# A change to a kernel

A Trainium2 kernel in raw Bass. Each change is traced through the code before it is run; then its result is given, and at the end why.

## The inputs

From the reference program:

~~~python
D_MODEL = 1024
BATCH = 1
SEQ = 1024
DEPTH = 2
N_MIXERS = 2
EPS = 1e-6
A_HEADS = 8
A_HEAD_DIM = D_MODEL // A_HEADS
A_KEY_DIM = A_HEADS * A_HEAD_DIM
A_VAL_DIM = A_HEADS * A_HEAD_DIM
A_QKV_DIM = 2 * A_KEY_DIM + A_VAL_DIM
A_IN_DIM = A_QKV_DIM + A_VAL_DIM + 2 * A_HEADS
CONV_WIDTH = 4
CHUNK = 64
B_HEADS = 8
B_HEAD_DIM = D_MODEL // B_HEADS
B_WIDTH = B_HEADS * B_HEAD_DIM
B_IN_DIM = 4 * B_WIDTH
Q_BLOCK = 128
N_A_LAYERS = (DEPTH + 1) // 2
N_B_LAYERS = DEPTH // 2
kernel_name = 'hybrid_gated_deltanet_stick_breaking'
_drawn_inputs = setup_inputs
def setup_inputs(seed: int = 0) -> dict:
    key = jax.random.key(seed)
    ks = jax.random.split(key, 14)
    f32 = jnp.float32
    x = jax.random.normal(ks[0], (BATCH, SEQ, D_MODEL), f32)
    norm_w = 1.0 + 0.02 * jax.random.normal(ks[1], (DEPTH, D_MODEL), f32)
    a_w_in = jax.random.normal(ks[2], (N_A_LAYERS, D_MODEL, A_IN_DIM), f32) * D_MODEL ** -0.5
    a_conv_w = jax.random.normal(ks[3], (N_A_LAYERS, CONV_WIDTH, A_QKV_DIM), f32) * CONV_WIDTH ** -0.5
    a_a_log = jnp.log(jax.random.uniform(ks[4], (N_A_LAYERS, A_HEADS), f32, 1.0, 16.0))
    dt = jnp.exp(jax.random.uniform(ks[5], (N_A_LAYERS, A_HEADS), f32, np.log(1e-3), np.log(1e-1)))
    a_dt_bias = dt + jnp.log(-jnp.expm1(-dt))
    a_o_norm = 1.0 + 0.02 * jax.random.normal(ks[6], (N_A_LAYERS, A_HEAD_DIM), f32)
    a_w_out = jax.random.normal(ks[7], (N_A_LAYERS, A_VAL_DIM, D_MODEL), f32) * A_VAL_DIM ** -0.5
    b_w_in = jax.random.normal(ks[8], (N_B_LAYERS, D_MODEL, B_IN_DIM), f32) * D_MODEL ** -0.5
    b_w_out = jax.random.normal(ks[9], (N_B_LAYERS, B_WIDTH, D_MODEL), f32) * B_WIDTH ** -0.5
    final_norm_w = 1.0 + 0.02 * jax.random.normal(ks[10], (D_MODEL,), f32)
    return {'x': x, 'norm_w': norm_w, 'a_w_in': a_w_in, 'a_conv_w': a_conv_w, 'a_a_log': a_a_log,
            'a_dt_bias': a_dt_bias, 'a_o_norm': a_o_norm, 'a_w_out': a_w_out,
            'b_w_in': b_w_in, 'b_w_out': b_w_out, 'final_norm_w': final_norm_w}
def setup_inputs(seed=0):
    import zlib
    import numpy as np
    out = dict(_drawn_inputs(seed))
    spreads = {}
    factors = {}
    for name, (base, spread) in spreads.items():
        noise = np.random.default_rng([zlib.crc32(name.encode()), seed]).standard_normal(out[name].shape)
        drawn = base * np.exp(spread * noise) if base else spread * noise
        out[name] = __import__('jax').numpy.asarray(drawn.astype(out[name].dtype))
    for name, factor in factors.items():
        out[name] = (out[name] * factor).astype(out[name].dtype)
    return out
~~~

## The kernel

This version passes the check below. Parts that the changes do not touch are left out, as marked.

~~~python
# ... lines 1 to 5 stand in the diff
ACT = mybir.ActivationFunctionType
F32 = mybir.dt.float32
F32R = mybir.dt.float32r
P = 128
D = 1024
T = 1024
KB = D // P
NC = T // P
H = 8
HALF = 512
MMS = 3 * KB
EPS = 1e-6
SMALL = 16
BLOCKS = P // SMALL
FIRST_LEVEL = 4
LEVELS = 4
SIDE = P // 2
BIG = 1e30
LN_EXP = "natural_log_exp_and_others"
# ... lines 25 to 46 left out
    def __init__(self, handle, per, credit=0):
        self.handle, self.per, self.credit = handle, per, credit
    def wait(self, eng, rnd, n):
        eng.wait_ge(self.handle, (rnd + self.credit) * self.per + n)
def build(nc, x, norm_w, a_w_in, a_conv_w, a_a_log, a_dt_bias, a_o_norm, a_w_out,
          b_w_in, b_w_out, final_norm_w, out):
    V, A, G, PE = nc.vector, nc.scalar, nc.gpsimd, nc.tensor
# ... lines 54 to 62 left out
    with ExitStack() as ctx:
        def sb(name, shape, dt=F32, stack=ctx):
            return stack.enter_context(nc.sbuf_tensor(name, shape, dt))
        def sem(name):
            return ctx.enter_context(nc.semaphore(name))
        psum = ctx.enter_context(nc.psum_tensor("psum", [P, 8, HALF], F32))
# ... lines 69 to 77 left out
        b_g = sb("b_g", [P, T], stack=qkvg_mem)
        qkvg_mem.close()
        home = sb("home", [P, HOME, T])
        w_raw = sb("w_raw", [P, 2, KB, P])
        w_hi = sb("w_hi", [P, 2, KB, P], F32R)
        w_lo = sb("w_lo", [P, 2, KB, P], F32R)
# ... lines 84 to 90 stand in the diff
        NORM_COL, ONORM_COL = 96, 120
        late_mem = ExitStack()
        late = sb("late", [P, KB - HOME, T], stack=late_mem)
# ... lines 94 to 108 left out
        delta_mem = ExitStack()
        def sd(name, shape):
            return sb(name, shape, stack=delta_mem)
        conv = late
        kT = sd("kT", [P, 2, NC, P])
        qT = sd("qT", [P, 2, NC, P])
        decT = sd("decT", [P, 2, NC, P])
# ... lines 116 to 118 left out
        low_mem = ExitStack()
        dec = sb("dec", [P, NC, P], stack=low_mem)
        low_mem.close()
        sq_lo_k = sb("sq_lo_k", [P, T], F32R, delta_mem)
        sums_mem = ExitStack()
        sumT = sb("sumT", [P, 2, NC, P], F32R, sums_mem)
# ... lines 125 to 140 stand in the diff
        row_a = sd("row_a", [P, 3, H])
        g_parts = sb("g_parts", [P, 2, H, NC], F32R, delta_mem)
        rhs = sd("rhs", [P, P])
        v_new = sd("v_new", [P, P])
        state = sd("state", [P, 2, P])
        ones_r = sb("ones_r", [P, P], F32R, delta_mem)
        upto = sd("upto", [P, P])
        after = sb("after", [P, P], F32R, delta_mem)
# ... lines 149 to 157 left out
        def flat(t):
            return t.rearrange("p a b -> p (a b)")
        def flat4(t):
# ... lines 161 to 171 stand in the diff
        def sa(name, shape):
            return sb(name, shape, stack=attn_mem)
        soft = sa("soft", [P, 2, T])
        stick = sa("stick", [P, 2, T])
        aT = sa("aT", [P, 2, NC, P])
        b_raw = sa("b_raw", [P, 4, T])
# ... lines 178 to 190 left out
        b12 = o_row[:, :, :].rearrange("p a (c t) -> p (a c) t", t=HALF)
        attn_mem.close()
        def sig(name, per, credit=0):
# ... lines 194 to 200 stand in the diff
        u_hi_done, u_lo_done = sem("u_hi_done"), sem("u_lo_done")
        res_out, late_in = sem("res_out"), sem("late_in")
        o_out, o_back = [sem(f"o_out{i}") for i in range(2)], [sem(f"o_back{i}") for i in range(H - 1)]
        b_out, bo_hi, bo_lo = [sem(f"b_out{i}") for i in range(2)], sem("bo_hi"), sem("bo_lo")
        oa_hi, oa_lo, ol_hi, ol_lo = sem("oa_hi"), sem("oa_lo"), sem("ol_hi"), sem("ol_lo")
        out_done = [sem(f"out_done{i}") for i in range(4)]
        consts, consts_d, consts_a = sem("consts"), sem("consts_d"), sem("consts_a")
# ... lines 208 to 219 left out
        b12_done, col_done, t_made, ub_hi = sem("b12_done"), sem("col_done"), sem("t_made"), sem("ub_hi")
        ub_lo_dve, ub_lo_pool = sem("ub_lo_dve"), sem("ub_lo_pool")
        pair_in = [sem(f"pair_in{i}") for i in range(2)]
        s_made, s_hi, s_lo = sem("s_made"), sem("s_hi"), sem("s_lo")
        pair_ready, pair_act, pair_dve = sem("pair_ready"), sem("pair_act"), sem("pair_dve")
        convs = sig("convs", 12)
# ... lines 226 to 238 stand in the diff
        gram_ready = sig("gram_ready", 4)
        gram_done = sig("gram_done", 4)
        qg_done = sig("qg_done", 1)
        tok_ready = sig("tok_ready", 4)
        tok_done = sig("tok_done", 4)
        lb_done = [sig(f"lb_done{g}", LEVELS) for g in range(2)]
# ... lines 245 to 247 left out
        INV_MM = 3 * LEVELS - 3
        INV_EV = 4 * LEVELS - 4
        inv_mm = [sig(f"inv_mm{g}", INV_MM) for g in range(2)]
# ... lines 251 to 259 left out
        state_done = sig("state_done", NC - 1)
# ... lines 261 to 266 stand in the diff
        on_done = sig("on_done", 2)
        og_done = sig("og_done", 2)
# ... lines 269 to 297 left out
        TAIL = [("out", cb) for cb in range(KB)] + [("again", cb) for cb in range(2, KB)]
# ... lines 299 to 522 left out
        SECOND_BANKS = (3, 5)
# ... lines 524 to 599 left out
        def half_range(half):
            return slice(half * HALF, (half + 1) * HALF)
# ... lines 602 to 609 left out
        Q_BLOCKS = list(range(NC - 1, -1, -1))
# ... lines 611 to 617 left out
        def banks(n):
            return psum[:, n:n + 2, :].rearrange("p a b -> p (a b)")
# ... lines 620 to 627 stand in the diff
        GATE_RAW = 5
        @block.sync
        def _(sp):
            sp.wait_ge(consts_d, 1)
            sp.dma_start(rows[0:NORM_COL, :], a_conv_w[0].rearrange("w (b c) -> (w b) c", c=P)
                         ).then_inc(par_in, 16)
# ... lines 634 to 649 left out
            load_w(sp, ("k", 0), of_a(("k", 0)))
# ... lines 651 to 658 stand in the diff
                sp.wait_ge(oa_lo, 2 * t + half + 1)
                sp.dma_start(o_rows[t, :, :, half_range(half)], o_part_a[:, :, :].bitcast(F32)).then_inc(o_out[half], 16)
# ... lines 661 to 677 left out
            for k in range(EARLY):
                sp.wait_ge(u_free, k + 1)
                for i, part in enumerate((u_hi, u_lo)):
                    sp.dma_start(part[:, k, :].bitcast(F32), o_rows[k, :, i]).then_inc(o_back[k], 16)
# ... lines 682 to 688 stand in the diff
                load_next(("early", cb))
            for i in range(2):
                load_w(sp, ("last", i), wao_v[:, EARLY:H, i * HALF:(i + 1) * HALF])
# ... lines 692 to 743 left out
            for key in TAIL[6:KB]:
# ... lines 745 to 751 stand in the diff
# ... lines 752 to 914 left out
        def _(act):
# ... lines 916 to 920 left out
            def input_hi(name, j):
# ... lines 922 to 928 left out
                elif name == "b12":
                    src = b12[:, j]
                    act.wait_ge(b12_done, j + 1)
                else:
                    act.wait_ge(t_made, T_ORDER.index((name, j)) + 1)
                    if name == "p4":
                        src = b12[:, j]
                        act.wait_ge(pair_ready, 4)
                A.activation(dst, src, ACT.Copy, scale=scale).then_inc(ub_hi, 1)
            def scaled_b12(j):
                A.activation(b12[:, j], xT(j)[:, half_range(1)], ACT.Copy,
                             scale=cols[:, NORM_COL + KB + j:NORM_COL + KB + j + 1]).then_inc(b12_done, 1)
# ... lines 941 to 978 left out
            act.wait_ge(consts_d, 4)
            for half in range(2):
                take("gate", half, gate_T[:, half_range(half)])
# ... lines 982 to 984 left out
# ... lines 985 to 991 stand in the diff
            act.wait_ge(gate_act, 3)
            A.activation(gtmp[:, 2], gtmp[:, 2], ACT.Exp, scale=-1.0).then_inc(gate_act, 1)
            act.wait_ge(gate_act, 4)
            A.activation(gtmp[:, 2], gtmp[:, 2], ACT.Ln, bias=1.0).then_inc(gate_act, 1)
            act.wait_ge(gate_dve, GATE_RAW)
            A.activation(g_parts[:, 0], graw[:, :, :], ACT.Copy).then_inc(graw_hi, 1)
            act.wait_ge(gate_pe, 4)
            gsum = [psum[:, 4, 64 * i:64 * i + 64].rearrange("p (h n) -> p h n", h=H) for i in range(3)]
            A.activation(gtmp[:, 0].rearrange("p n h -> p (n h)").rearrange("p (h n) -> p h n", h=H),
# ... lines 1001 to 1019 stand in the diff
            def silu_vz(t):
                if t + 1 < H:
                    convs.wait(act, t + 1, 12)
                    A.activation(conv[:, 2], conv[:, 2], ACT.Silu).then_inc(silu_v.handle, 1)
                if t >= 0:
                    act.wait_ge(proj_taken, FIRST["z", t] + 2)
                    if t > 0:
                        og_done.wait(act, t - 1, 2)
                    A.activation(z_s[:, :], raw[:, 1 if t < H - 1 else 0, 3:], ACT.Silu).then_inc(silu_z.handle, 1)
# ... lines 1029 to 1035 stand in the diff
            def square_o(t, half):
                o_ready.wait(act, t, half + 1)
                if half == 1:
                    on_done.wait(act, t, 1)
# ... lines 1040 to 1045 stand in the diff
                             ).then_inc(ol_hi, 1)
            def stored_hi(t, half):
                og_done.wait(act, t, half + 1)
                if half == 1:
                    act.wait_ge(o_out[0], 16 * (t + 1))
                elif t > 0:
                    act.wait_ge(o_out[1], 16 * t)
                A.activation(o_part_a[:, 0], o_gated[:, :], ACT.Copy).then_inc(oa_hi, 1)
            def recur(t, s):
                n = s // 3
                if s % 3 == 1:
                    vn_ready.wait(act, t, n + 1)
# ... lines 1058 to 1063 stand in the diff
                    square_o(t, 1)
# ... lines 1065 to 1081 stand in the diff
                    norm_done.wait(act, h, 1)
                    args_ready.wait(act, h, 3)
                    A.activation(flat(dec), banks(4), ACT.Copy).then_inc(dec_ready.handle, 1)
                if s == LEVEL_AT[1] - 1:
                    qg_done.wait(act, h, 1)
                for l in range(1, LEVELS):
# ... lines 1088 to 1098 left out
                    if s == LEVEL_AT[l]:
                        for g in range(2):
                            inv_mm[g].wait(act, h, 3 * l - 1)
                            if l == 1 and g == 0:
                                cross_zero.wait(act, h, 1)
                            for i in range(2):
                                own = slice(i * SIDE, (i + 1) * SIDE)
                                A.activation(crossed(g)[own, :, own], product_bank(g)[own, :, own], ACT.Copy
# ... lines 1107 to 1131 stand in the diff
                        stored_hi(t - 1, 1)
                    if (t, s) in LATE_AT:
                        late_hi(*LATE_AT[t, s])
# ... lines 1135 to 1140 stand in the diff
                half, cb = i // KB, i % KB
# ... lines 1142 to 1164 left out
            def take_pair(p, name):
                first = 0 if p % 2 == 0 else 2
                n, dst = (1, b_raw[:, first + 1]) if name == "p1" else (2, b_raw[:, first])
# ... lines 1168 to 1284 left out
        def _(dve):
# ... lines 1286 to 1323 left out
            def take_pair(p, name):
# ... lines 1325 to 1327 left out
                dst, so_far = {"p6": (one[:, after_half], two[:, before]), "p7": (two[:, after_half], two[:, before]),
# ... lines 1329 to 1345 left out
            def output_lower(h, part_no):
                t = half_range(1 - part_no)
                dve.wait_ge(bo_hi, 2 * h + part_no + 1)
                V.tensor_tensor(o_part[:, 0, t], o_row[:, 0, t], o_part[:, 1, t].bitcast(F32), ALU.subtract
                                ).then_inc(bo_lo, 1)
            def rms_by_tokens(rnd):
                dve.wait_ge(rst_ready, rnd + 1)
# ... lines 1353 to 1359 stand in the diff
            dve.wait_ge(cols_done, 1)
# ... lines 1361 to 1374 left out
            V.tensor_tensor(logits[:, :, :], gate_bank[:, :, P - 2 * H:P],
                            rs_tok[:, :].unsqueeze(2).broadcast_to((P, NC, 2 * H)), ALU.mult
                            ).then_inc(logit_done, 1)
            dve.wait_ge(gate_act, 1)
            V.tensor_scalar(gtmp[:, 0], gtmp[:, 0], 1.0, None, ALU.add).then_inc(gate_dve, 1)
# ... lines 1380 to 1386 stand in the diff
            V.scalar_tensor_tensor(out=gtmp[:, 3], in0=gtmp[:, 1], scalar=0.0, in1=gtmp[:, 2],
                                   op0=ALU.max, op1=ALU.add).then_inc(gate_dve, 1)
            dve.wait_ge(gate_dve, 4)
            V.scalar_tensor_tensor(out=graw[:, :, :], in0=by_head(gtmp[:, 3]), scalar=-1.0,
                                   in1=row_a[:, 2, :].unsqueeze(2).broadcast_to((P, H, NC)),
                                   op0=ALU.mult, op1=ALU.mult).then_inc(gate_dve, 1)
# ... lines 1393 to 1396 left out
            def conv_tap(h, tap_no):
                s, w = tap_no // 4, tap_no % 4
                col = (3 * w + s) * H + h
                tap, by = raw[:, s % 2, w:w + T], cols[:, col:col + 1]
                if w == 0:
# ... lines 1402 to 1410 stand in the diff
                    convs.wait(dve, h, tap_no)
                    V.scalar_tensor_tensor(out=conv[:, s], in0=tap, scalar=by, in1=conv[:, s],
                                           op0=ALU.mult, op1=ALU.add).then_inc(convs.handle, 1)
# ... lines 1414 to 1452 left out
            def late_lo(t, half, n):
                dve.wait_ge(ol_hi, n)
# ... lines 1455 to 1464 stand in the diff
                V.tensor_tensor(o_nrm[:, :], o_nrm[:, :], o_rs[:, :], ALU.mult).then_inc(on_done.handle, 1)
                on_done.wait(dve, t, half + 1)
                silu_z.wait(dve, t, 1)
                dst = o_gated[:, :]
# ... lines 1469 to 1471 left out
                else:
                    dve.wait_ge(proj_ready, FIRST["z", H - 1] + 2)
                    dst = o_raw[:, t, half_range(half)]
# ... lines 1475 to 1479 left out
            def recur(t, s):
# ... lines 1481 to 1487 left out
                if s % 3 == 2 and n < NC - 1:
# ... lines 1489 to 1491 left out
                    else:
                        state_done.wait(dve, t, n)
                        V.scalar_tensor_tensor(out=state[:, (n + 1) % 2], in0=state[:, n % 2],
# ... lines 1495 to 1501 stand in the diff
                c = h % 2
                dec_ready.wait(dve, h, 3)
                gram_ready.wait(dve, h, 2 * half + 1)
                for i in range(4):
                    n = 4 * half + i
                    L = V.scalar_tensor_tensor(out=dec[:, n, :], in0=psum[:, (6, 4)[half], i * P:(i + 1) * P],
# ... lines 1508 to 1534 left out
            def solve_row(h, r):
# ... lines 1536 to 1540 left out
                if r + 1 < SMALL:
                    broadcast_row(h, r + 1)
                terms_done.wait(dve, h, r)
                V.tensor_reduce(small_T[:, :, r:r + 1], terms[:, :, 0:r + 1], axis=mybir.AxisListType.X, op=ALU.add
                                ).then_inc(small_done.handle, 1)
# ... lines 1546 to 1560 stand in the diff
                if ROWS_AT <= s < ROWS_AT + 5:
                    for r in range(3 * (s - ROWS_AT) + 1, 3 * (s - ROWS_AT) + 4):
                        solve_row(h, r)
                if s == 12:
                    small_done.wait(dve, h, SMALL - 1)
                    for g in range(2):
                        V.tensor_tensor(half_of(invT[:, c], g).rearrange("p n (b r) -> p n b r", b=BLOCKS),
# ... lines 1568 to 1573 stand in the diff
                        for g in range(2):
                            inv_mm[g].wait(dve, h, 3 * l)
# ... lines 1576 to 1582 left out
            V.tensor_reduce(own_col[:, :], ident[:, :].rearrange("p (b c) -> p c b", b=BLOCKS),
                            axis=mybir.AxisListType.X, op=ALU.add).then_inc(small_const, 1)
            dve.wait_ge(small_const, 1)
            dve.wait_ge(consts, CONSTS_A)
# ... lines 1587 to 1595 stand in the diff
                    for half in range(2):
                        take_a((part, 0), half)
# ... lines 1598 to 1614 stand in the diff
                        h = t + (1 if tap_no >= 8 else 2)
                        if h < H:
                            conv_tap(h, tap_no)
# ... lines 1618 to 1634 stand in the diff
                            ).then_inc(col_done, 1)
# ... lines 1636 to 1662 left out
            def mask(h, s):
# ... lines 1664 to 1667 left out
            def softplus_sum(h, s):
                w, slot, bk = (Q_BLOCKS[s] + 1) * P, s % 2, 2 + 2 * (s % 2)
# ... lines 1670 to 1679 left out
            def exponent(h, s):
                w, slot, bk = (Q_BLOCKS[s] + 1) * P, s % 2, 2 + 2 * (s % 2)
# ... lines 1682 to 1791 left out
            def add_block(key, half):
# ... lines 1793 to 1797 left out
                bk = SECOND_BANKS[half] if key == TAIL[1] else half if key == TAIL[0] else tail_bank(g)
                V.tensor_tensor(xT(cb)[:, half_range(half)], psum[:, bk],
# ... lines 1800 to 1806 stand in the diff
                V.scalar_tensor_tensor(out=fin_o[:, n % 4], in0=banks(FIN_BANKS[n]), scalar=fin_s[:, n, 1:2],
                                       in1=fin_w[:, :], op0=ALU.mult, op1=ALU.mult).then_inc(fin_done, 1)
# ... lines 1809 to 1824 left out
        def _(pe):
# ... lines 1826 to 1840 left out
            def turned_free(cb):
# ... lines 1842 to 1844 left out
                if by_act:
# ... lines 1846 to 1852 stand in the diff
# ... lines 1853 to 1878 left out
            for i, m in enumerate((upto, after, ones)):
                dst = psum[:, 4, 64 * i:64 * i + 64]
                if m is after:
                    for n in range(2):
                        mm = PE.matmul(dst, m[:, :], g_parts[:, n].rearrange("p h n -> p (h n)"), start=n == 0, stop=n == 1)
                else:
                    mm = PE.matmul(dst, m[:, :], flat_g, start=True, stop=True)
                mm.then_inc(gate_pe, 1)
# ... lines 1887 to 1895 stand in the diff
                if s % 3 == 0 and n > 0:
                    state_done.wait(pe, t, n)
                    PE.matmul(psum[:, 2, 0:P], kT[:, c, n, :], state[:, n % 2], start=True, stop=True
                              ).then_inc(ks_ready.handle, 1)
                if s % 3 == 1:
                    if n == 0:
# ... lines 1902 to 1909 stand in the diff
                              start=True, stop=True).then_inc(vn_ready.handle, 1)
                    if n == 4:
                        osq_done.wait(pe, t, 1)
                        o_copied.wait(pe, t, 1)
# ... lines 1914 to 1926 left out
            def turn(h, s):
                l, c = LEVEL_AT.index(s + 1), h % 2
                for g in range(2):
# ... lines 1930 to 1933 left out
                    mm.then_inc(inv_mm[g].handle, 1)
            def prepare(h, s, t):
                c = h % 2
                if s == 0:
                    if h > 0:
# ... lines 1939 to 1957 stand in the diff
                                               start=i == 0, stop=i == 1)
                        mm.then_inc(args_ready.handle, 1)
                if s == 3:
                    dec_ready.wait(pe, h, 2)
                    for n in range(NC):
# ... lines 1963 to 1976 stand in the diff
# ... lines 1977 to 1979 left out
                    for n, src in enumerate((flat(kT[:, c]), conv[:, 2])):
# ... lines 1981 to 1985 left out
                for l in range(1, LEVELS):
# ... lines 1987 to 1995 left out
                    if s == LEVEL_AT[l] + 1:
# ... lines 1997 to 2000 left out
                        for g in range(2):
# ... lines 2002 to 2005 left out
# ... lines 2006 to 2013 stand in the diff
# ... lines 2014 to 2022 left out
                    if s == 13 and t >= 0:
                        if t + 1 < H:
# ... lines 2025 to 2030 stand in the diff
            def late_squares(first, last):
                for cb in range(first, last):
                    pe.wait_ge(b_sq, KB + cb + 1)
                    PE.matmul(psum[:, 3], ones[:, :], late_square(cb), start=cb == 0, stop=cb == KB - 1).then_inc(b_sum, 1)
                if last == KB:
                    PE.matmul(psum[:, 2], ones[:, :], acc[:, half_range(0)], start=True, stop=True).then_inc(nsum_ready, 1)
# ... lines 2037 to 2047 left out
            def scores(h, s):
                w, bk, qb = (Q_BLOCKS[s] + 1) * P, 2 + 2 * (s % 2), Q_BLOCKS[s]
# ... lines 2050 to 2177 left out
~~~

## The check

Each version is built for the chip and then run in the instruction-level simulator with its race detector on. The run must end, and the outputs must be finite and agree with the reference within bounds. A version can fail by a data race, a semaphore race, a deadlock, NaN or inf, wrong values, a read of memory that it has not written, or a refusal by the build. The simulator fills memory that was never written with NaN and refuses most reads of bytes that still belong to an earlier tile.

## Change 1, to the kernel above

~~~diff
--- before.py
+++ after.py
@@ -1,5 +1,5 @@
 from contextlib import ExitStack
-from math import log
+from math import sqrt
 import concourse.bass as bass
 from concourse import mybir
 ALU = mybir.AluOpType
@@ -84,7 +84,7 @@
         ident = sb("ident", [P, P])
         ones = sb("ones", [P, P])
         eps_d = sb("eps_d", [P, 1])
-        q_scale = sb("q_scale", [P, 1])
+        eps_o = sb("eps_o", [P, 1])
         cols = sb("cols", [P, P])
         rsb = sb("rsb", [P, T])
         rs_tok = sb("rs_tok", [P, NC])
@@ -125,16 +125,16 @@
         sums_mem.close()
         Lb = sd("Lb", [P, 2, 4, P])
         inv = sd("inv", [P, 2, 4, P])
-        Xs = sb("Xs", [P, 2, 4, P], stack=low_mem)
-        low_mem.close()
-        sq_lo_q = sb("sq_lo_q", [P, T], F32R, delta_mem)
+        row_L_t = sd("row_L_t", [P, 2, NC, SMALL])
         inv_first = sd("inv_first", [P, 2, 4, SIDE])
         raw = sd("raw", [P, 2, 3 + T])
         z_s = sd("z_s", [P, T])
         o_nrm = sd("o_nrm", [P, HALF])
         o_sq = sd("o_sq", [P, HALF])
         o_gated = sd("o_gated", [P, HALF])
-        sq_hi = sb("sq_hi", [P, 2, T], F32R, delta_mem)
+        sq_hi = sb("sq_hi", [P, T], F32R, delta_mem)
+        q_sq_first = sd("q_sq_first", [P, HALF])
+        q_sq_second = sd("q_sq_second", [P, 2, HALF])
         o_part_a = sb("o_part_a", [P, 2, HALF], F32R, delta_mem)
         graw = sd("graw", [P, H, NC])
         gates = sd("gates", [P, H, 4, NC])
@@ -161,11 +161,10 @@
             return t[:, :, :, :].rearrange("p a b c -> p (a b c)")
         gtmp = flat(k_tail[:, 0:2, :]).rearrange("p (i n h) -> p i n h", i=4, n=NC)
         eg = flat4(inv)
-        row_L = flat4(Xs)[:, 0:2 * NC * SMALL].rearrange("p (a n c) -> p a n c", a=2, n=NC)
-        sq_kq = (flat(dec[:, :, :]), flat4(Xs))
-        sq_lo = (sq_lo_k, sq_lo_q)
-        rs_kq = sq_kq
+        row_L = row_L_t[:, :, :, :]
+        sq_k = rs_k = flat(dec[:, :, :])
         o_rs = o_sq
+        o_sq_hi, o_sq_lo = sq_hi[:, 0:HALF], sq_hi[:, HALF:T]
         delta_mem.close()
         late_mem.close()
         attn_mem = ExitStack()
@@ -194,7 +193,8 @@
             return Signal(sem(name), per, credit)
         phase = sem("phase")
         x_in = [sem(f"x_in{i}") for i in range(KB)]
-        par_in, row_in, fin_in = sem("par_in"), sem("row_in"), sem("fin_in")
+        par_in = sem("par_in")
+        COLS_IN, ROWS_IN, FIN_IN = 48, 80, 96
         w_in = [sem(f"w_in{i}") for i in range(2)]
         hi_done, lo_done = sem("hi_done"), sem("lo_done")
         proj_ready, proj_taken = sem("proj_ready"), sem("proj_taken")
@@ -226,13 +226,14 @@
         silu_kq = sig("silu_kq", 2)
         silu_v = sig("silu_v", 1)
         silu_z = sig("silu_z", 1)
-        sq_ready = sig("sq_ready", 2)
-        sq_hi_done, sq_lo_done = sig("sq_hi_done", 2), sig("sq_lo_done", 2)
+        sq_ready = sig("sq_ready", 1)
+        sq_hi_done, sq_lo_done = sig("sq_hi_done", 1), sig("sq_lo_done", 1)
         sum_in = sig("sum_in", 2)
-        sums_ready = sig("sums_ready", 2)
-        ln_done = sig("ln_done", 2)
-        rs_ready = sig("rs_ready", 2)
-        norm_done = sig("norm_done", 2)
+        sums_ready = sig("sums_ready", 1)
+        ln_done = sig("ln_done", 1)
+        rs_ready = sig("rs_ready", 1)
+        norm_done = sig("norm_done", 1)
+        q_sq_done = sig("q_sq_done", 2)
         args_ready = sig("args_ready", 3)
         dec_ready = sig("dec_ready", 3)
         dec_mask = sig("dec_mask", 1)
@@ -261,6 +262,8 @@
         o_ready = sig("o_ready", 2)
         osq_done = sig("osq_done", 2)
         o_copied = sig("o_copied", 2)
+        o_split = sig("o_split", 6)
+        O_ADDED, O_HI, O_LO = 1, 2, 3
         osum_ready = sig("osum_ready", 2)
         oln_done = sig("oln_done", 2)
         ors_ready = sig("ors_ready", 2)
@@ -620,8 +623,7 @@
         ACT_HOME = (2, 5)
         def turned(cb):
             return banks(2 + 2 * (cb % 3))
-        def turn_of(h, n):
-            return n if h > 0 else 1 - n
+        SUM_BANKS = (5, 7)
         FIN_BANKS = (2, 4, 6, 2, 4, 6, 0, 2)
         gate_bank = banks(2).rearrange("p (n c) -> p n c", n=NC)
         CONSTS_A = 11 + 3 * LEVELS
@@ -651,8 +653,8 @@
             sp.wait_ge(res_out, 16 * (KB - HOME))
             arrive(sp)
             all_arrived(sp, 1)
-            sp.dma_start(row_a[:, 0, :], a_a_log.broadcast_to((P, H))).then_inc(row_in, 16)
-            sp.dma_start(row_a[:, 1, :], a_dt_bias.broadcast_to((P, H))).then_inc(row_in, 16)
+            sp.dma_start(row_a[:, 0, :], a_a_log.broadcast_to((P, H))).then_inc(par_in, 16)
+            sp.dma_start(row_a[:, 1, :], a_dt_bias.broadcast_to((P, H))).then_inc(par_in, 16)
             for key in (("v", 0), ("q", 1), ("k", 1)):
                 load_w(sp, key, of_a(key))
             def store_o(t, half):
@@ -682,7 +684,9 @@
             for cb in range(3, HOME + 1):
                 load_next(("early", cb))
             tok_ready.wait(sp, H - 1, 4)
-            norm_done.wait(sp, H - 1, 2)
+            qg_done.wait(sp, H - 1, 1)
+            norm_done.wait(sp, H - 1, 1)
+            q_sq_done.wait(sp, H - 1, 2)
             for k in range(HOME, KB):
                 sp.dma_start(xT(k), resid[0, k]).then_inc(late_in, 16)
             for cb in range(HOME + 1, KB):
@@ -745,7 +749,7 @@
                 load_w(sp, key, wbo_v[:, :, key[1] * P:(key[1] + 1) * P])
                 if key == TAIL[6]:
                     sp.dma_start(fin_w[:, :], final_norm_w.rearrange("(a n) -> a n", a=1).broadcast_to((P, D))
-                                 ).then_inc(fin_in, 16)
+                                 ).then_inc(par_in, 16)
             for n in range(NC):
                 sp.wait_ge(fin_done, n + 1)
                 sp.dma_start(out_v[n], fin_o[:, n % 4]).then_inc(out_done[n % 4], 16)
@@ -985,7 +989,7 @@
             all_arrived(act, 1)
             act.wait_ge(logit_done, 1)
             A.activation(gtmp[:, 0], logits[:, :, 0:H], ACT.Exp, scale=-1.0).then_inc(gate_act, 1)
-            act.wait_ge(row_in, 32)
+            act.wait_ge(par_in, ROWS_IN)
             A.activation(row_a[:, 2], row_a[:, 0], ACT.Exp).then_inc(gate_act, 1)
             act.wait_ge(gate_dve, 3)
             A.activation(gtmp[:, 2], gtmp[:, 1], ACT.Abs).then_inc(gate_act, 1)
@@ -1001,19 +1005,24 @@
                          gsum[0], ACT.Exp).then_inc(gate_act, 1)
             A.activation(gates[:, :, 2, :], gsum[1], ACT.Exp).then_inc(gate_act, 1)
             A.activation(gates[:, :, 3, :], gsum[2], ACT.Exp).then_inc(gate_act, 1)
-            def square_kq(h, n):
+            def square_k(h):
                 if h > 0:
                     for g in range(2):
-                        if n == 0:
-                            lb_done[g].wait(act, h - 1, LEVELS)
-                        else:
-                            inv_mm[g].wait(act, h - 1, INV_MM)
-                silu_kq.wait(act, h, turn_of(h, n) + 1)
-                A.activation(sq_kq[n], conv[:, 1 - n], ACT.Square).then_inc(sq_ready.handle, 1)
-                sq_ready.wait(act, h, turn_of(h, n) + 1)
-                A.activation(sq_hi[:, n], sq_kq[n], ACT.Copy).then_inc(sq_hi_done.handle, 1)
-                if turn_of(h, n) == 1:
-                    A.preload_act_table_set(LN_EXP)
+                        lb_done[g].wait(act, h - 1, LEVELS)
+                silu_kq.wait(act, h, 2)
+                A.activation(sq_k, conv[:, 1], ACT.Square).then_inc(sq_ready.handle, 1)
+                sq_ready.wait(act, h, 1)
+                A.activation(sq_hi[:, :], sq_k, ACT.Copy).then_inc(sq_hi_done.handle, 1)
+                A.preload_act_table_set(LN_EXP)
+            def square_q(h, half):
+                if half == 0:
+                    if h > 0:
+                        o_split.wait(act, h - 1, O_ADDED)
+                elif h > 1:
+                    o_split.wait(act, h - 2, 3 + O_ADDED)
+                silu_kq.wait(act, h, 2)
+                A.activation(q_sq_first[:, :] if half == 0 else q_sq_second[:, h % 2], conv[:, 0, half_range(half)],
+                             ACT.Square, scale=P * sqrt(EPS)).then_inc(q_sq_done.handle, 1)
             def silu_conv(h, s):
                 convs.wait(act, h, 4 * s + 4)
                 A.activation(conv[:, s], conv[:, s], ACT.Silu).then_inc(silu_kq.handle, 1)
@@ -1029,7 +1038,7 @@
                 A.preload_act_table_set(LN_EXP)
             def norm_scale(t, half):
                 osum_ready.wait(act, t, half + 1)
-                A.activation(o_rs[:, :], psum[:, 5 if half == 0 else 2], ACT.Ln, bias=eps_d[:, 0:1], scale=1.0 / P
+                A.activation(o_rs[:, :], psum[:, SUM_BANKS[half]], ACT.Ln, bias=eps_o[:, 0:1], scale=1.0 / P
                              ).then_inc(oln_done.handle, 1)
                 oln_done.wait(act, t, half + 1)
                 A.activation(o_rs[:, :], o_rs[:, :], ACT.Exp, scale=-0.5).then_inc(ors_ready.handle, 1)
@@ -1040,6 +1049,15 @@
                 elif t > 0:
                     on_done.wait(act, t - 1, 2)
                 A.activation(o_sq[:, :], psum[:, 3], ACT.Square).then_inc(osq_done.handle, 1)
+                if half == 1:
+                    og_done.wait(act, t, 1)
+                elif t > 0:
+                    og_done.wait(act, t - 1, 2)
+                A.activation(o_nrm[:, :], psum[:, 3], ACT.Copy, scale=cols[:, ONORM_COL:ONORM_COL + 1]
+                             ).then_inc(o_copied.handle, 1)
+            def upper_o(t, half):
+                o_split.wait(act, t, 3 * half + O_ADDED)
+                A.activation(o_sq_hi, o_sq[:, :], ACT.Copy).then_inc(o_split.handle, 1)
             def late_hi(t, half):
                 og_done.wait(act, t, half + 1)
                 A.activation(u_hi[:, t, half_range(half)], o_raw[:, t, half_range(half)], ACT.Copy
@@ -1058,6 +1076,8 @@
                     A.activation(v_new[:, :], psum[:, 2, P:2 * P], ACT.Copy).then_inc(vn_done.handle, 1)
                 if s == 12:
                     square_o(t, 0)
+                if s == 13:
+                    upper_o(t, 0)
                 if s == 14:
                     norm_scale(t, 0)
                 if s == SLOTS - 1:
@@ -1065,17 +1085,17 @@
             def prepare(h, s):
                 c = h % 2
                 if s == 0:
-                    for n in range(2):
-                        sums_ready.wait(act, h, n + 1)
-                        A.activation(rs_kq[n], banks(4 + 2 * n), ACT.Ln, bias=eps_d[:, 0:1]
-                                     ).then_inc(ln_done.handle, 1)
+                    sums_ready.wait(act, h, 1)
+                    A.activation(rs_k, banks(4), ACT.Ln, bias=eps_d[:, 0:1]).then_inc(ln_done.handle, 1)
                 if s == 1:
-                    for n in range(2):
-                        ln_done.wait(act, h, n + 1)
-                        A.activation(rs_kq[n], rs_kq[n], ACT.Exp, scale=-0.5,
-                                     bias=(0.0, q_scale[:, 0:1])[n]).then_inc(rs_ready.handle, 1)
+                    ln_done.wait(act, h, 1)
+                    A.activation(rs_k, rs_k, ACT.Exp, scale=-0.5).then_inc(rs_ready.handle, 1)
+                if s == 5:
+                    square_q(h, 1)
+                if s == 13:
+                    square_q(h, 0)
                 if s == 2:
-                    for n, (dst, bk) in enumerate(((flat(decT[:, c]), 6), (eg, 4))):
+                    for n, (dst, bk) in enumerate(((eg, 4), (flat(decT[:, c]), 6))):
                         args_ready.wait(act, h, n + 1)
                         A.activation(dst, banks(bk), ACT.Exp).then_inc(dec_ready.handle, 1)
                 if s == 3:
@@ -1107,25 +1127,27 @@
                                              ).then_inc(inv_ev[g].handle, 1)
             split_hi(("v", 0))
             split_hi(("q", 1))
-            for n in (1, 0):
-                silu_conv(0, 1 - n)
-                square_kq(0, n)
+            for part_no in (0, 1):
+                silu_conv(0, part_no)
+            square_k(0)
             split_hi(("k", 1))
             for t in range(-1, H):
                 for s in range(SLOTS):
-                    if s == 0 and t >= 1:
+                    if s == 2 and t >= 1:
                         norm_scale(t - 1, 1)
                     if t >= 0:
                         recur(t, s)
                     if t + 1 < H:
                         prepare(t + 1, s)
+                    if s == 0 and t >= 1:
+                        upper_o(t - 1, 1)
                     if s == 7:
                         silu_vz(t)
                     if s == 20 and t + 2 < H:
                         for part_no in (1, 0):
                             silu_conv(t + 2, part_no)
-                    if s in (21, 22) and t + 2 < H:
-                        square_kq(t + 2, s - 21)
+                    if s == 21 and t + 2 < H:
+                        square_k(t + 2)
                     if s == HI_AT[0] and 0 <= t < EARLY:
                         stored_hi(t, 0)
                     if s == HI_AT[1] and 1 <= t <= EARLY:
@@ -1135,6 +1157,7 @@
                     for key in blocks_ended(t, s):
                         if after_next(key)[0] != "out":
                             split_hi(after_next(key))
+            upper_o(H - 1, 1)
             norm_scale(H - 1, 1)
             late_hi(H - 1, 1)
             for i in range(2 * KB):
@@ -1353,7 +1376,7 @@
                 V.tensor_copy(rs_tok[:, :], psum[:, 5, 0:NC]).then_inc(rst_done, 1)
             V.memset(rows[:, :], 0.0).then_inc(consts_d, 1)
             V.memset(ones[:, :], 1.0).then_inc(consts_d, 1)
-            V.memset(q_scale[:, :], -0.5 * log(P)).then_inc(consts_d, 1)
+            V.memset(eps_o[:, :], EPS * EPS * P).then_inc(consts_d, 1)
             V.memset(eps_d[:, :], EPS).then_inc(consts_d, 1)
             dve.wait_ge(cols_ready, 1)
             V.tensor_copy(cols[:, :], psum[:, 0, 0:P]).then_inc(cols_done, 1)
@@ -1380,7 +1403,7 @@
             dve.wait_ge(gate_dve, 1)
             V.reciprocal(gates[:, :, 0, :], by_head(gtmp[:, 0])).then_inc(gate_dve, 1)
             dve.wait_ge(logit_done, 1)
-            dve.wait_ge(row_in, 32)
+            dve.wait_ge(par_in, ROWS_IN)
             V.tensor_tensor(gtmp[:, 1], logits[:, :, H:2 * H],
                             row_a[:, 1:2, :].broadcast_to((P, NC, H)), ALU.add).then_inc(gate_dve, 1)
             dve.wait_ge(gate_act, 5)
@@ -1402,9 +1425,13 @@
                     if h > 0:
                         if s == 2:
                             tok_ready.wait(dve, h - 1, 4)
+                        elif s == 1:
+                            norm_done.wait(dve, h - 1, 1)
+                            sq_ready.wait(dve, h - 1, 1)
                         else:
-                            norm_done.wait(dve, h - 1, 2)
-                            sq_ready.wait(dve, h - 1, 2)
+                            qg_done.wait(dve, h - 1, 1)
+                            gram_ready.wait(dve, h - 1, 4)
+                            q_sq_done.wait(dve, h - 1, 2)
                     dve.wait_ge(proj_taken, FIRST["qkv"[s], h] + 2)
                     V.tensor_scalar(conv[:, s], tap, by, None, ALU.mult).then_inc(convs.handle, 1)
                 else:
@@ -1455,10 +1482,14 @@
                 V.tensor_tensor(u_lo[:, t, half_range(half)], o_raw[:, t, half_range(half)],
                                 u_hi[:, t, half_range(half)].bitcast(F32), ALU.subtract
                                 ).then_inc(ol_lo, 1)
-            def copy_o(t, half):
+            def add_q(t, half):
                 osq_done.wait(dve, t, half + 1)
-                V.tensor_scalar(o_nrm[:, :], psum[:, 3], cols[:, ONORM_COL:ONORM_COL + 1], None, ALU.mult
-                                ).then_inc(o_copied.handle, 1)
+                q_sq_done.wait(dve, t, 2)
+                V.tensor_tensor(o_sq[:, :], o_sq[:, :], q_sq_first[:, :] if half == 0 else q_sq_second[:, t % 2], ALU.add
+                                ).then_inc(o_split.handle, 1)
+            def lower_o(t, half):
+                o_split.wait(dve, t, 3 * half + O_HI)
+                V.tensor_tensor(o_sq_lo, o_sq[:, :], o_sq_hi.bitcast(F32), ALU.subtract).then_inc(o_split.handle, 1)
             def norm_o(t, half):
                 o_copied.wait(dve, t, half + 1)
                 ors_ready.wait(dve, t, half + 1)
@@ -1495,7 +1526,7 @@
                                                scalar=gates[:, t, 3, n:n + 1], in1=psum[:, 2, 2 * P:3 * P],
                                                op0=ALU.mult, op1=ALU.add).then_inc(state_done.handle, 1)
                 if s == 12:
-                    copy_o(t, 0)
+                    add_q(t, 0)
                 if s == 15:
                     norm_o(t, 0)
             def gram(h, half):
@@ -1546,15 +1577,13 @@
             def prepare(h, s):
                 c = h % 2
                 if s == 2:
-                    for n, (dst, part_no) in enumerate(((kT, 1), (qT, 0))):
-                        rs_ready.wait(dve, h, n + 1)
-                        V.tensor_tensor(flat(dst[:, c]), conv[:, part_no], rs_kq[n], ALU.mult
-                                        ).then_inc(norm_done.handle, 1)
+                    rs_ready.wait(dve, h, 1)
+                    V.tensor_tensor(flat(kT[:, c]), conv[:, 1], rs_k, ALU.mult).then_inc(norm_done.handle, 1)
                 if s in (4, 5):
                     gram(h, s - 4)
                 if s == 5:
-                    dec_ready.wait(dve, h, 2)
-                    V.tensor_tensor(flat(qT[:, c]), flat(qT[:, c]), eg, ALU.mult).then_inc(qg_done.handle, 1)
+                    dec_ready.wait(dve, h, 1)
+                    V.tensor_tensor(flat(qT[:, c]), conv[:, 0], eg, ALU.mult).then_inc(qg_done.handle, 1)
                 if s == 6:
                     small_blocks(h)
                     broadcast_row(h, 1)
@@ -1568,6 +1597,8 @@
                                         small_T[:, 4 * g:4 * g + 4, :].unsqueeze(2).broadcast_to((P, 4, BLOCKS, SMALL)),
                                         own_block[:, :].unsqueeze(1).unsqueeze(3).broadcast_to((P, 4, BLOCKS, SMALL)),
                                         ALU.mult).then_inc(t0_done[g].handle, 1)
+                    if h > 0:
+                        lower_o(h - 1, 0)
                     tokens(h, 0)
                 for l in range(1, LEVELS):
                     if s == LEVEL_AT[l] + 1:
@@ -1587,9 +1618,9 @@
             dve.wait_ge(gate_dve, 7)
             dve.wait_ge(gate_act, 8)
             dve.wait_ge(nrs_done, 1)
-            def square_lo(h, n):
-                sq_hi_done.wait(dve, h, turn_of(h, n) + 1)
-                V.tensor_tensor(sq_lo[n][:, :], sq_kq[n], sq_hi[:, n].bitcast(F32), ALU.subtract
+            def square_lo(h):
+                sq_hi_done.wait(dve, h, 1)
+                V.tensor_tensor(sq_lo_k[:, :], sq_k, sq_hi[:, :].bitcast(F32), ALU.subtract
                                 ).then_inc(sq_lo_done.handle, 1)
             for part_no, part in enumerate("qkv"):
                 if part != "q":
@@ -1598,17 +1629,19 @@
                 if part != "v":
                     for tap_no in range(4 * part_no, 4 * part_no + 4):
                         conv_tap(0, tap_no)
-                if part == "k":
-                    square_lo(0, 1)
-            square_lo(0, 0)
+            square_lo(0)
             for t in range(-1, H):
                 for s in range(SLOTS):
                     if t >= 0:
                         recur(t, s)
+                    if s == 12 and t == H - 1:
+                        lower_o(t, 0)
                     if s == 0 and t >= 1:
-                        copy_o(t - 1, 1)
+                        add_q(t - 1, 1)
                     if t + 1 < H:
                         prepare(t + 1, s)
+                    if s == 1 and t >= 1:
+                        lower_o(t - 1, 1)
                     if s == 3 and t >= 1:
                         norm_o(t - 1, 1)
                     for tap_no in TAPS_AT.get(s, ()):
@@ -1618,17 +1651,19 @@
                     for n, at in enumerate(LATE_AT):
                         if (t, s - 1) == at:
                             late_lo(*LATE_AT[at], n + 1)
-                    if s in (22, 23) and t + 2 < H:
-                        square_lo(t + 2, s - 22)
+                    if s == 22 and t + 2 < H:
+                        square_lo(t + 2)
                     if s == LO_AT[0] and 0 <= t < EARLY:
                         stored_lo(t, 0)
                     if s == (LO_AT[1] if t < EARLY else LO_AT_LAST) and 1 <= t <= EARLY:
                         stored_lo(t - 1, 1)
                     for key, half in ended(t, s):
                         take(key, half)
-            copy_o(H - 1, 1)
+            add_q(H - 1, 1)
             for i in range(2):
                 add_output(i, LAST_GROUP + i, 16 * (KB - HOME))
+                if i == 0:
+                    lower_o(H - 1, 1)
             norm_o(H - 1, 1)
             late_lo(H - 1, 1, 4)
             V.tensor_scalar(minus_col[:, :], cols[:, NORM_COL + KB:NORM_COL + KB + HALF_KB], -1.0, None, ALU.mult
@@ -1800,7 +1835,7 @@
                                 xT(cb)[:, half_range(half)], ALU.add).then_inc(proj_taken, 1)
             def normalise(n):
                 if n == 0:
-                    dve.wait_ge(fin_in, 16)
+                    dve.wait_ge(par_in, FIN_IN)
                 dve.wait_ge(fin_rs, n + 1)
                 if n >= 4:
                     dve.wait_ge(out_done[n % 4], 16 * (n // 4))
@@ -1846,7 +1881,7 @@
                     pe.wait_ge(xt_act, by_act)
                 pe.wait_ge(xt_dve, cb + 1 - by_act)
             pe.wait_ge(consts, 2)
-            pe.wait_ge(par_in, 48)
+            pe.wait_ge(par_in, COLS_IN)
             PE.transpose(psum[:, 0, 0:P], rows[:, :], ident[:, :]).then_inc(cols_ready, 1)
             pe.wait_ge(cols_done, 1)
             for cb in range(KB):
@@ -1887,9 +1922,10 @@
             for part in "kv":
                 products((part, 0), 0, 2 * MMS)
             def sum_squares_o(t, half):
-                osq_done.wait(pe, t, half + 1)
-                PE.matmul(psum[:, 5 if half == 0 else 2], ones[:, :], o_sq[:, :], start=True, stop=True
-                          ).then_inc(osum_ready.handle, 1)
+                o_split.wait(pe, t, 3 * half + O_LO)
+                for i, part in enumerate((o_sq_hi, o_sq_lo)):
+                    mm = PE.matmul(psum[:, SUM_BANKS[half]], ones_r[:, :], part, start=i == 0, stop=i == 1)
+                mm.then_inc(osum_ready.handle, 1)
             def recur(t, s):
                 n, c = s // 3, t % 2
                 half, quarter = n // 4, slice(n % 4 * P, (n % 4 + 1) * P)
@@ -1902,8 +1938,6 @@
                         for g in range(2):
                             inv_up[g].wait(pe, t, LEVELS - 1)
                         tok_done.wait(pe, t, 4)
-                        if t > 0:
-                            oln_done.wait(pe, t - 1, 2)
                     else:
                         rhs_done.wait(pe, t, n)
                     PE.matmul(psum[:, 2, P:2 * P], invT[:, c, n, :], rhs[:, :] if n > 0 else v_beta[:, 0, :],
@@ -1939,19 +1973,18 @@
                         tok_done.wait(pe, h - 1, 4)
                         for g in range(2):
                             inv_up[g].wait(pe, h - 1, LEVELS - 1)
-                    for n in range(2):
-                        if n == 1 and t >= 1:
-                            sum_squares_o(t - 1, 1)
-                        sq_lo_done.wait(pe, h, n + 1 if h > 0 else 2)
-                        for half in range(2):
-                            for i, part in enumerate((sq_hi[:, n], sq_lo[n][:, :])):
-                                mm = PE.matmul(psum[:, 4 + 2 * n + half], ones_r[:, :], part[:, half_range(half)],
-                                               start=i == 0, stop=i == 1)
-                        mm.then_inc(sums_ready.handle, 1)
+                    sq_lo_done.wait(pe, h, 1)
+                    for half in range(2):
+                        for i, part in enumerate((sq_hi[:, :], sq_lo_k[:, :])):
+                            mm = PE.matmul(psum[:, 4 + half], ones_r[:, :], part[:, half_range(half)],
+                                           start=i == 0, stop=i == 1)
+                    mm.then_inc(sums_ready.handle, 1)
                 if s == 2:
                     sum_in.wait(pe, h, 2)
-                    ln_done.wait(pe, h, 2)
-                    for mask, bk in ((after[:, :], 6), (ones_r[:, :], 4)):
+                    ln_done.wait(pe, h, 1)
+                    for mask, bk in ((ones_r[:, :], 4), (after[:, :], 6)):
+                        if bk == 6 and t >= 1:
+                            oln_done.wait(pe, t - 1, 2)
                         for half in range(2):
                             for i in range(2):
                                 mm = PE.matmul(bank(bk + half), mask, half_of(sumT[:, i], half),
@@ -1963,14 +1996,15 @@
                         mm = PE.transpose(psum[:, 4 + n // 4, n % 4 * P:(n % 4 + 1) * P], decT[:, c, n, :], ident[:, :])
                     mm.then_inc(args_ready.handle, 1)
                 if s == 4:
-                    norm_done.wait(pe, h, 2)
+                    norm_done.wait(pe, h, 1)
+                    silu_kq.wait(pe, h, 2)
                     for half in range(2):
                         if half == 1:
                             dec_ready.wait(pe, h, 3)
-                        for src, bk in ((kT, (6, 4)[half]), (qT, (7, 5)[half])):
+                        for src, bk in ((flat(kT[:, c]), (6, 4)[half]), (conv[:, 0], (7, 5)[half])):
                             for i in range(4):
                                 n = 4 * half + i
-                                mm = PE.matmul(psum[:, bk, i * P:(i + 1) * P], kT[:, c, n, :], src[:, c, n, :],
+                                mm = PE.matmul(psum[:, bk, i * P:(i + 1) * P], kT[:, c, n, :], src[:, n * P:(n + 1) * P],
                                                start=True, stop=True)
                             mm.then_inc(gram_ready.handle, 1)
                 if s in (12, 22):
@@ -2006,8 +2040,6 @@
                             mm.then_inc(inv_mm[g].handle, 1)
             for t in range(-1, H):
                 for s in range(SLOTS):
-                    if s == 0 and t == H - 1:
-                        sum_squares_o(t - 1, 1)
                     done = 0
                     if (t, s) == (-1, 0):
                         done = FILL_FIRST[0]
@@ -2025,6 +2057,8 @@
                             tok_done.wait(pe, t + 1, 1)
                         sum_squares_o(t, 0)
                     fill(t, s, done)
+                    if s == 1 and t >= 1:
+                        sum_squares_o(t - 1, 1)
             sum_squares_o(H - 1, 1)
             for i in range(2 * KB):
                 last_group(i)
~~~

### Trace

1. The hunks, in order.
- Import: `log` becomes `sqrt`.
- `q_scale` becomes `eps_o`, with a new memset value.
- Memory: `Xs`/`sq_lo_q` go and `row_L_t` comes. `sq_hi` halves to [P, T]. `q_sq_first` and `q_sq_second` are new.
- Views: `o_sq_hi`/`o_sq_lo` are the halves of `sq_hi`; `sq_k = rs_k` is `dec`; `eg` stays `flat4(inv)`.
- Semaphores: `row_in`/`fin_in` fold into `par_in` (48, 80, 96). The norm signals drop to one per round. `q_sq_done` (2) and `o_split` (6) are new.
- The o sums move to banks 5 and 7.
- SP: row and final-weight loads count on `par_in`; the tail waits change.
- ACT: `square_k`, `square_q`, `upper_o`, and the o copy moves here. `prepare(h, 2)` exchanges `eg` and `decT`.
- DVE: `add_q`, `lower_o`; no q normalisation; conv guards change.
- PE: o sums use hi/lo parts; q sums go; the two masks at s == 2 change places; gram reads `conv[:, 0]`.

2. Space. Removed per partition: 4096 bytes for `Xs`/`sq_lo_q` and 4096 for half of `sq_hi`. Added: `row_L_t` 2·8·16·4 = 1024, `q_sq_first` 2048, `q_sq_second` 4096. The total falls by 1024.

3. Algebra. With S = Σq², the true o is o_raw/sqrt(P(S+eps)). Its normalised form is o_raw/sqrt(mean(o_raw²) + P·eps·S + P·eps²). The new code squares q with `scale=P * sqrt(EPS)`, giving P²·eps·q². The ones matmul sums it and `scale=1.0 / P` leaves P·eps·S. `EPS * EPS * P` is the last term. Values agree, and the decay factor `eg` still multiplies q.

4. `par_in`. Could row DMAs meet PE's wait for 48? SP issues them after `all_arrived(sp, 1)`. The arrivals of the other engines are partly unprinted, but the columns PE loads there feed work that precedes that phase. The `FIN_IN` DMA is far behind the ACT and DVE waits for 80, through the weight chain. Nothing printed shows a mixing of counts.

5. `o_split`. Round t counts: `add_q(t, 0)` 1, `upper_o` waits 1 and makes 2, `lower_o` waits 2 and makes 3, then 4, 5, 6 for half 1. Each step waits for its predecessor, or, for 4, follows 3 on the DVE queue. For t = 0 these are 1..6, for t = 7 they are 43..48. At t = H-1 the separate `lower_o(t, 0)` call supplies the one that `prepare` no longer issues.

6. Does `lower_o` at s == 12 lock DVE? It needs ACT's `upper_o` at s == 13, behind `vn_ready` n = 4 on PE. `t0_done` is issued before `lower_o`. The rhs operation and `TAPS_AT` are in omitted lines, so the exact slack cannot be counted; no cycle is printed.

7. `sq_hi` shared between k squares and o squares. `square_k(t + 2)` at s == 21 follows `norm_scale(t, 0)`, which waited for `osum_ready`, so PE has read the o halves. `upper_o(t - 1, 1)` at s == 0 comes after `prepare`, whose `sums_ready.wait(act, h, 1)` proves that PE finished with the k squares. `lower_o` inherits this through `O_HI`. The sharing is ordered.

8. `q_sq_first` and `q_sq_second`. `square_q(h, 0)` waits for `o_split(h-1, 1)`, the reader of the single buffer. `square_q(h, 1)` waits for `o_split(h-2, 4)`, the reader of slot h % 2. `add_q` waits for both increments. `conv[:, 0]` is overwritten only after `qg_done`, `gram_ready` 4 and `q_sq_done` 2, which are all its readers. This closes.

9. The mask exchange. Where do the bytes of `sumT` lie? `sumT` is [P, 2, NC, P], 2·8·128·4 = 8192 bytes, entered on `sums_mem`. `sums_mem.close()` follows at once, and the next allocations are `Lb`, 2·4·128·4 = 4096 bytes, and `inv`, 4096 bytes. So `Lb` lies on `sumT[:, 0]` and `inv` on `sumT[:, 1]`. `eg = flat4(inv)` is therefore exactly `sumT[:, 1]`.

10. PE at s == 2 now runs `((ones_r[:, :], 4), (after[:, :], 6))`. Each mask runs two halves times two parts, with `sumT[:, i]` as moving operand, i = 0 and 1, then one `mm.then_inc(args_ready.handle, 1)`. Round h = 0: count 1 after the four bank-4 matmuls, count 2 after the four bank-6 matmuls. Both groups read `sumT[:, 1]`.

11. ACT at s == 2 now runs `((eg, 4), (flat(decT[:, c]), 6))`. Its first trip has n = 0: `args_ready.wait(act, h, 1)`, then `A.activation(eg, banks(4), ACT.Exp)`. At h = 0 the count 1 says only that the ones products are complete. The `after` products, two of which read `sumT[:, 1]`, may still be pending. The Exp writes all 1024 columns there.

12. Does another wait order the pair? ACT's earlier waits at this point include `ln_done`, `sums_ready` and, for t >= 1, `osum_ready(t-1, 2)`; all concern work earlier than the `after` products. PE's added `oln_done.wait(pe, t - 1, 2)` before bank 6 concerns the o logarithm and precedes `eg` on ACT, so it holds PE later without holding ACT. In the former order `after` ran first and `eg` waited for count 2, so every read of `sumT` was complete. The exchange removed that. The same happens in each round h = 0..7. The Trainium skill's overview states that engines run in parallel and meet only through semaphores, so nothing else closes this.

13. Bank side. Bank 7 for the o sum of half 1 is protected: PE waits for `oln_done(t-1, 2)` before bank 6/7 is rewritten, and ACT reaches `norm_scale` at s == 2 ahead of `prepare`. No deadlock arises: its sum is issued by PE at s == 1.

14. Weighing. The algebra, the space and the shared `sq_hi` hold. The printed fault is the unordered pair: ACT writes `eg` over `sumT[:, 1]` while PE's `after` matmuls read it, from the first head on, on every schedule unordered. Wrong decay values would follow only behind it. The forecast is a data race reported in the first `prepare`.

Verdict before the run: it fails with a data race (chance of passing: 4 in 100).

### Result

The version failed with a data race.

~~~text
RaceCondition: Single-core race (core 0)
WRITE(inv) without proper synchronization with prior op READ(sumT) which is PE instruction #307, but this WRITE is only synchronized with PE instructions through #305.
Prior Instruction I-7583 :  PE Matmult out=[dt.float32@psum_set+3072:[[4096, 128], [1, 512]]] in=[dt.float32r@sumT_set+1024:[[2048, 128], [1, 512]], dt.float32r@after_set:[[128, 128], [1, 128]]] start_tensor_calc=False stop_tensor_calc=True tile_size=(128, 128) tile_position=(0, 0) 
Current Instruction I-1246 : ACT Activation wait:S[args_ready]>=1 out=[dt.float32@inv_set:[[1024, 128], [1, 1024]]] in=[dt.float32@psum_set+2048:[[4096, 128], [1, 1024]], 0, 1, 0] func=ActivationFunctionType.Exp  update:S[dec_ready]++1
~~~

## Trying a fix

Steps 9 to 12 found this: PE #307 is the bank-6 `after` product (`psum`+3072) reading `sumT[:, 1]` (+1024). I-1246's `args_ready`>=1 covers PE only through #305, the last bank-4 product. Requiring count 2 before `eg` covers every reader and keeps the new order.

~~~diff
--- before.py
+++ after.py
@@ -1097,5 +1097,5 @@
                 if s == 2:
                     for n, (dst, bk) in enumerate(((eg, 4), (flat(decT[:, c]), 6))):
-                        args_ready.wait(act, h, n + 1)
+                        args_ready.wait(act, h, 2)
                         A.activation(dst, banks(bk), ACT.Exp).then_inc(dec_ready.handle, 1)
                 if s == 3:
~~~

Count 2 is on the last `after` matmul, so the Exp into `eg` follows every read of `sumT`. No counts or bytes change. PE's wait for `oln_done` before bank 6 cannot lock, since ACT issues that `norm_scale` before `prepare`; count 3 follows `dec_ready` 2. The remaining risk is a later fault hidden by this early stop, likely in unprinted tap slots, fills or bank 7's later users. Chance of passing: 77 in 100.

The patched version deadlocked.

~~~text
DeadlockException: Deadlock detected!
simulate(): machine quiescent with 25 timeline(s) still parked — deadlock:
  core 0 I-10955: parked on DeviceAcquire { device: Engine { engine: PE, component: WAIT_STAGE }, role: OTHER, parts: DeviceParts { mask: 65535, mode: 0 } }
  core 0 I-10955: parked on SemWait { wait: SyncWait { sync_type: semaphore, id: 231, ant_name: Some("o_split"), wait_mode: sem_ge_imm, wait_value: Some(48), wait_reg: None }, receive_overhead_ns: 29 }
  core 0 I-10956: parked on DeviceAcquire { device: Engine { engine: PE, component: WAIT_STAGE }, role: OTHER, parts: DeviceParts { mask: 65535, mode: 0 } }
  core 0 I-10959: parked on DeviceAcquire { device: Engine { engine: PE, component: WAIT_STAGE }, role: OTHER, parts: DeviceParts { mask: 65535, mode: 0 } }
[cut]
~~~

### A second try, on top of the first

The run no longer reports the `sumT` race; a second fault, hidden by that early stop, now shows. PE is parked on `o_split`>=48, which is 6·7 + 3·1 + 3: `sum_squares_o(H - 1, 1)` waiting for `lower_o(H - 1, 1)`. The list is cut, so no DVE line is shown. DVE calls `add_output(0, LAST_GROUP, ...)` first, which likely waits for the product of `last_group(0)`. PE issues that only after `sum_squares_o(H - 1, 1)`, so each waits for the other. The change set this off by placing `lower_o` inside the loop; formerly PE waited only for ACT's `osq_done`. `lower_o` has to precede `add_output(0)`. Moving it on DVE leaves PE's group order alone. Inside the rounds, `lower_o(t - 1, 1)` at s == 1 already precedes the PE sum's dependent work.

~~~diff
--- before.py
+++ after.py
@@ -1661,8 +1661,7 @@
                         take(key, half)
             add_q(H - 1, 1)
+            lower_o(H - 1, 1)
             for i in range(2):
                 add_output(i, LAST_GROUP + i, 16 * (KB - HOME))
-                if i == 0:
-                    lower_o(H - 1, 1)
             norm_o(H - 1, 1)
             late_lo(H - 1, 1, 4)
~~~

`add_q` makes 46, ACT's `upper_o` makes 47 without needing `add_output`, and `lower_o` makes 48; PE then sums and reaches `last_group(0)`, so the cycle opens. Counts and space stay the same. The remaining risk is in the tail: bank 7's later users and the memory reused after `delta_mem` rest on left-out lines, and wrong values could still follow. Chance of passing: 80 in 100.

The patched version passed the check.

The pass confirms both edits together; the first alone deadlocked, the second alone was not run, and no chip ran them. It bears out that `add_output(0)` held DVE back; its body and `last_group` are left out, so which of its waits held it stays the second try's guess. "`lower_o` has to precede `add_output(0)`" is too strong: PE's `sum_squares_o(H - 1, 1)` after `last_group(0)` is another candidate. Both faults are cured. Given up are `eg`'s overlap with the `after` products and `add_output(0)` ahead of `lower_o`.

## Why change 1 failed

The first rule comes from the message: a write may not start until a wait covers the last reader on another engine. Formerly `after` ran first and `eg` waited for count 2. The Trainium skill's overview says engines run in parallel and that unsynced access to the same memory is a real hazard, so on a chip the values could be wrong: the `after` products may read Exp results in place of `sumT[:, 1]`.

The second rule comes from the deadlock: work that one queue owes another must not stand behind a wait for something the other issues later. Formerly the last o sum waited only for ACT's `osq_done`, which needed nothing that DVE issues after the loop.

The trace in hindsight. The forecast of a data race was right, and steps 9 to 12 decided it. The trace did not foresee the second fault. Step 13's "No deadlock arises: its sum is issued by PE at s == 1" is false for the last head: that sum stands after the loop, ahead of `last_group(i)`, and there the run locked. Step 5 counted `o_split` to 48 but did not ask whether DVE could reach the call that makes 48.

Recounted: space removed 8192 bytes against 7168 added; `par_in` 48, 80, 96; `o_split` 43 to 48 for t = 7.

Steps 4 and 6 rested partly on left-out lines. The patched version keeps the `par_in` counts, the `lower_o` calls at s == 12 and the `oln_done` wait before bank 6, so its pass bears out steps 4 and 6 and step 13's protection of bank 7 in the simulator.

To carry over. When instructions that raise or wait for one semaphore change places, check for each write over bytes that another engine reads whether the count its writer waits for still covers the last reader; a buffer that overlays an operand counts as those bytes. When an engine gains a new wait, check also the code after the loop: what it waits for must not stand behind something that this engine issues later.
